# A change to a kernel

A Trainium2 kernel in raw Bass. Each change is traced through the code before it is run; then its result is given, and at the end why.

## The inputs

From the reference program:

~~~python
D_MODEL = 1024
BATCH = 1
SEQ = 256
DEPTH = 2
HEAD_DIM = 64
MIX_HALF = D_MODEL // 2
SGU_GROUPS = 4
SGU_WIDTH = MIX_HALF
SGU_GROUP_DIM = SGU_WIDTH // SGU_GROUPS
CHUNK = 128
DIFF_HEADS = MIX_HALF // (2 * HEAD_DIM)
DIFF_QK = DIFF_HEADS * 2 * HEAD_DIM
DIFF_V = DIFF_HEADS * 2 * HEAD_DIM
Q_BLOCK = 128
DIL_PAIRS = ((128, 1), (512, 4), (2048, 16))
DIL_GROUPS = len(DIL_PAIRS)
DIL_HEADS = MIX_HALF // HEAD_DIM
DIL_WIDTH = DIL_HEADS * HEAD_DIM
WIN_BLOCK = 128
CONV_WIDTH = MIX_HALF
CONV_K = 31
EVEN_IN = 2 * SGU_WIDTH + 2 * DIFF_QK + DIFF_V
ODD_IN = 2 * DIL_GROUPS * DIL_WIDTH + DIL_WIDTH + 2 * CONV_WIDTH
MIX_OUT = SGU_WIDTH + DIFF_V
N_EVEN = (DEPTH + 1) // 2
N_ODD = DEPTH // 2
N_EXPERTS = 16
N_EXPERT_GROUPS = 4
EXPERTS_PER_GROUP = N_EXPERTS // N_EXPERT_GROUPS
TOP_K = 2
EXPERT_FF = D_MODEL // 2
RMS_EPS = 1e-6
LN_EPS = 1e-5
kernel_name = 'hybrid_sgu_diffattn_dilated_conformer_moe'
~~~

The reference program's inputs, by name, type and shape:

~~~text
x: float32 [1, 256, 1024]
c: float32 [1, 1024]
norm1_g: float32 [2, 1024]
norm2_g: float32 [2, 1024]
ada_w: float32 [2, 1024, 6144]
ada_b: float32 [2, 6144]
ev_w_in: float32 [1, 1024, 2560]
ev_w_out: float32 [1, 1024, 1024]
sgu_ln_g: float32 [1, 512]
sgu_ln_b: float32 [1, 512]
sgu_w: float32 [1, 4, 128, 128]
sgu_b: float32 [1, 4, 128]
lam_q1: float32 [1, 64]
lam_k1: float32 [1, 64]
lam_q2: float32 [1, 64]
lam_k2: float32 [1, 64]
diff_subln_g: float32 [1, 128]
od_w_in: float32 [1, 1024, 4608]
od_w_out: float32 [1, 1024, 1024]
conv_w: float32 [1, 31, 512]
conv_b: float32 [1, 512]
conv_ln_g: float32 [1, 512]
conv_ln_b: float32 [1, 512]
router_w: float32 [1024, 16]
router_b: float32 [16]
moe_w_gu: float32 [2, 16, 1024, 1024]
moe_w_down: float32 [2, 16, 512, 1024]
final_g: float32 [1024]
~~~

## The kernel

This version passes the check below. Parts that the changes do not touch are left out, as marked.

~~~python
from contextlib import ExitStack
import concourse.bass as bass
from concourse import mybir
ALU = mybir.AluOpType
ACT = mybir.ActivationFunctionType
AX = mybir.AxisListType.X
F32 = mybir.dt.float32
F32R = mybir.dt.float32r
I32 = mybir.dt.int32
P = 128
D = 1024
KC = D // P
T = 2
# ... lines 14 to 16 left out
W = 512
# ... lines 18 to 33 left out
BLOCK = [(0,), (1,), (2,), (3, 4), (5,), (5,), (6, 7)] + [(k,) for k in range(8, 14)] + [(14, 15)]
# ... lines 35 to 37 left out
BLOCKS = len(BLOCK)
def columns(b):
    return [POS] if b == SECOND else list(BLOCK[b])
def body_items(ada):
    out = [("A", a) for a in (range(4) if ada else (10, 11))]
    out += [("X", 0), ("X", 1), ("D", 0), ("X", 2), ("D", 1), ("Y", 2), ("D", 2)]
    for b in range(NATURAL, BLOCKS + 1):
        if b < BLOCKS and b != SECOND:
# ... lines 46 to 48 left out
        if b < BLOCKS and b != SECOND:
# ... lines 50 to 65 left out
def y_uses():
    out = [("H", g, n) for g, n, k in FIRST_ROWS if k == 2]
    for b in range(BLOCKS):
# ... lines 69 to 71 left out
    return out + [("D", BLOCKS - 1)]
def t_uses():
    out = [("H", g, n) for g, n, k in FIRST_ROWS if k == 3]
    for b in range(BLOCKS):
# ... lines 76 to 78 left out
        if b % 2 == 1 or b == BLOCKS - 1:
            out.append(("PT", b // 2))
    return out + [("T", BLOCKS - 1)]
# ... lines 82 to 102 left out
        self.before = at // PANELS
# ... lines 104 to 132 left out
def trunk(nc, x, cols, rows, router_b, ada_w, ev_w_in, ev_w_out, sgu_w, od_w_in, od_w_out, w_gu, w_down,
          final_g, out):
    ctx = ExitStack()
    with ctx:
# ... lines 137 to 140 left out
        ring = sb("ring", [P, PANELS, KC * W])
        xs = sb("xs", [P, T, D])
        xh = sb("xh", [P, T, D])
# ... lines 144 to 152 left out
        flag = sb("flag", [P, 2], I32)
# ... lines 154 to 161 left out
        bank = [ctx.enter_context(nc.psum_tensor(f"bank{b}", [P, 512], F32)) for b in range(8)]
        mixT = xh[:, :, :].rearrange("p t (a n) -> p (t a) n", n=2 * P)
# ... lines 164 to 181 left out
        ssq, rms_t, rstd = sm(8, 2), sm(10, 2), sm(12, 2)
        shift = lambda l, s, c: mod[:, l, 24 * s + c:24 * s + c + 1]
        scale = lambda l, s, c: mod[:, l, 24 * s + 8 + c:24 * s + 9 + c]
# ... lines 185 to 231 left out
        acc_even = [gb[:, 1, 0:W], gb[:, 1, W:2 * W]]
        acc_odd = [gb[:, 0, 0:W], gb[:, 0, W:2 * W]]
        acc_experts = acc_odd + [gb[:, 1, W:2 * W], view(512, W)]
# ... lines 235 to 244 left out
        x_hi, x_lo = sb("x_hi", [P, T, D], F32R), sb("x_lo", [P, T, D], F32R)
# ... lines 246 to 251 left out
        front = [[view(o, KC * P) for o in (1024, 4096, 5120, 6144)],
                 [xh[:, 0, :], xh[:, 1, :], gb[:, 0, :], view(3072, KC * P)]]
# ... lines 254 to 263 left out
        router_sum = view(0, 2 * P)
# ... lines 265 to 280 left out
        router_part, router_out, pick_step = (sem(n) for n in ("router_part", "router_out", "pick_step"))
        quarter, xh_dve = sem("quarter"), sem("xh_dve")
# ... lines 283 to 285 left out
        x_ready, ssq_ready, pow_done, xh_ready, xT_ready = (sem(n) for n in (
            "x_ready", "ssq_ready", "pow_done", "xh_ready", "xT_ready"))
        hT_dve, hT_act = sem("hT_dve"), sem("hT_act")
# ... lines 289 to 300 left out
        lgm_ready, pr_ready, oh_ready, flag_ready = (sem(n) for n in ("lgm_ready", "pr_ready", "oh_ready", "flag_ready"))
# ... lines 302 to 308 left out
        hi_ready, lo_ready = sem("hi_ready"), sem("lo_ready")
# ... lines 310 to 315 left out
        ada_v = [ada_w[l].rearrange("(c p) (s j m) -> s j p c m", p=P, s=3, m=W) for l in range(2)]
# ... lines 317 to 323 left out
        def built(l, j):
            return (BLOCKS // 2) * l + j + 1
        def mapped(l, g):
            return len(GROUPS) * l + g + 1
        def nth(l, b):
            return BLOCKS * l + b + 1
# ... lines 330 to 343 left out
        def _(sp):
# ... lines 345 to 348 left out
            def load_pre(l):
                offs = dict(EV_ORDER if l == 0 else OD_ORDER)
                for k, (kind, n) in enumerate(PRE[l]):
# ... lines 352 to 354 left out
                    elif kind == "in":
                        src = (ev_v if l == 0 else od_v)[:, :, offs[n]:offs[n] + W]
                    else:
                        src = out_v[l][:, :, n * W:(n + 1) * W]
# ... lines 359 to 368 left out
            def load_body(l):
                e = {k: k for k in range(NATURAL)}
                for at, (kind, k) in enumerate(BODY[l]):
# ... lines 372 to 374 left out
                    if (kind, k) == ("X", NATURAL):
                        sp.wait_ge(lo_ready, 2 * (l + 1))
# ... lines 377 to 382 left out
                    if k not in e:
                        if k == NATURAL:
                            sp.wait_ge(order_ready, l + 1)
                        e[k] = sp.value_load(order[0:1, k:k + 1], min_val=0, max_val=POS - 1)
# ... lines 387 to 403 left out
            def overflow(l):
                sp.wait_ge(flag_ready, l + 1)
                over = sp.value_load(flag[0:1, l:l + 1])
                with sp.If(over > 0):
                    end = BODY_AT[l] + len(BODY[l])
                    for at in range(end - PANELS, end):
                        sp.wait_ge(panel_done[at % PANELS], at // PANELS + 1)
                    with sp.Fori(0, POS) as e:
                        sp.wait_ge(ov_pe[l], e * 20 + 1)
                        sp.dma_start(rows4(0), gu_v[l][0, e]).then_inc(ov_in[l], 16)
                        sp.dma_start(rows4(1), gu_v[l][1, e]).then_inc(ov_in[l], 16)
                        sp.dma_start(rows4(2), dn_v[l][e]).then_inc(ov_in[l], 16)
                    sp.wait_ge(ov_pe[l], 20 * POS)
            sp.dma_start(col[:, :], cols).then_inc(cols_in, 16)
            for l in range(2):
                load_pre(l)
                load_body(l)
                overflow(l)
        @block.gpsimd
        def _(pool):
# ... lines 424 to 455 left out
            roots = [(rstd, rms_t), (mv[:, 2:3], mv[:, 3:4]), (mv[:, 2:3], mv[:, 3:4]),
                     (ms4[:, 4:8], ms4[:, 0:4]), (ms4[:, 4:8], ms4[:, 0:4]), (rstd, rms_t), (rstd, rms_t),
                     (mv[:, 2:4], mv[:, 0:2]), (rstd, rms_t), (rstd, rms_t)]
            def root(n):
                to, of = roots[n]
                pool.wait_ge(pow_asked, n + 1)
                pool.tensor_tensor(to, of, minus_half.to_broadcast([P, of.shape[1]]), ALU.pow).then_inc(pow_done, 1)
            root(0)
            pool.wait_ge(sguw_in, 16)
            pool.affine_select(out=sgw, in_=sgw, compare_op=ALU.is_ge, fill=0.0, base=0,
                               pattern=[[0, 4], [-1, P]], channel_multiplier=1).then_inc(sguw_masked, 1)
            for n in range(1, 5):
                root(n)
            pool.iota(slot_no.rearrange("p (a b) -> p a b", a=2), [[0, 2], [1, SLOTS]], base=1, channel_multiplier=0,
                      allow_small_or_imprecise_dtypes=True).then_inc(slots_ready, 1)
            for at, n, base in ((0, 2, 0), (2, 1, SORTED - 1), (3, 2, 2), (5, 6, 6), (11, 2, 4)):
                pool.iota(target[:, at:at + n], [[1, n]], base=base, channel_multiplier=0,
                          allow_small_or_imprecise_dtypes=True).then_inc(slots_ready, 1)
            pool.tensor_tensor(router_pick, ident[:, 0:16], ident[:, 32:48], ALU.add).then_inc(pick_step, 1)
            pool.wait_ge(pick_step, 1)
# ... lines 476 to 490 stand in the diff
        @block.tensor
        def _(pe):
            turn, misc = Turn(), Turn()
            def take(which):
                sems = turn_free if which is turn else misc_free
                if which.n:
                    pe.wait_ge(sems, which.value())
            def give(which, ins):
                ins.then_inc(turn_full if which is turn else misc_full, 1)
                which.tick()
            def transposes(blocks, which=None, rows_=P):
                which = which or turn
                b = bank[6] if which is turn else bank[7]
                take(which)
                for k, src in enumerate(blocks):
                    ins = pe.transpose(b[:, k * P:(k + 1) * P], src, ident[:, :])
                give(which, ins)
            def norm_T(ph):
# ... lines 509 to 523 stand in the diff
                    ins.then_inc(xT_ready, 1)
                if ph == 1:
                    next_row(3)
                if ph == 3:
                    keep_busy(1, bank[6])
                if ph % 2 == 1:
                    pe.wait_ge(hT_dve, 4 * (ph + 1))
                    pe.wait_ge(hT_act, 4 * (ph + 1))
            def keep_busy(n, b=bank[5]):
                for _ in range(n):
                    pe.matmul(b[:, :], ident[:, :], ident[:, :].unsqueeze(1).to_broadcast([P, 4, P]),
                              start=True, stop=True)
            def ada_sum(acc, pl):
                take(misc)
                pe.wait_ge(panel_done[pl.slot], pl.done)
                ins = column_sums(bank[7], 0, acc, ones[:, 0:1])
                give(misc, ins)
            def column_sums(b, at, acc, one):
                for m in range(4):
                    for g in range(0, P, 32):
                        ins = pe.matmul(b[g:g + 32, at + m:at + m + 1], acc[:, m * P + g:m * P + g + 32], one,
# ... lines 545 to 588 left out
                                        ident[:, :], start=True, stop=True)
                    give(misc, ins)
            def fill(l, f, part=None):
                p = f // 2
                kind, name, _ = FILLS[l][f]
                pl = pre_place(l, (kind, name))
                banks = [fill_bank(2 * p, l), fill_bank(2 * p + 1, l)]
                tokens = kind == "out" or name in ("v", "u", "vd")
                if f % 2 == 0 and f >= 4 and part != 1:
                    pe.wait_ge(*emptied(l, f - 4))
                    pe.wait_ge(*emptied(l, f - 3))
                conv_first = l == 1 and kind == "out"
                if conv_first and name == 0 and f % 2 == 0:
                    pe.wait_ge(dout_ready, 4)
                first, last = (4, 3) if conv_first else (0, KC - 1)
                half = 1 - f % 2 if conv_first else f % 2
                x_part, w = (mixT if kind == "out" else hT), panel(pl.slot)
                if f % 2 == 0:
                    pe.wait_ge(panel_in[pl.slot], pl.landed)
                first_c = 4 * half + (2 if part == 1 else 0)
# ... lines 609 to 618 stand in the diff
                                            start=(c == first), stop=(c == last), skip_group_check=True)
                        else:
                            for m in range(2):
                                ins = pe.matmul(banks[h][:, m * 256:(m + 1) * 256],
                                                w[:, c, (2 * h + m) * P:(2 * h + m + 1) * P], x_part[:, c, :],
                                                start=(c == 0 and m == 0), stop=(c == KC - 1), skip_group_check=True)
                if f % 2 == 1 and part != 0:
                    ins.then_inc(panel_done[pl.slot], 1)
            def attention(l, g, between):
                base = 6 * (g if l == 0 else g + 1)
                q, k = qT[g % 2], kT[g % 2]
                s_, p_ = (sc, pT) if l == 0 else (sc_o, pT_o)
                todo = list(between)
                for step in ATT_PE[l]:
                    if step == "F":
                        if todo:
                            for f in todo.pop(0):
                                f()
                        continue
                    j = int(step[1])
# ... lines 639 to 785 left out
            def route(l):
# ... lines 787 to 790 left out
                ins.then_inc(router_part, 1)
# ... lines 792 to 794 left out
                pe.wait_ge(router_out, l + 1)
                for t in range(T):
                    ins = pe.matmul(bank[7][:, t * 16:(t + 1) * 16], router_sum[:, t * P:(t + 1) * P], router_pick,
# ... lines 798 to 801 left out
                keep_busy(9 - l, bank[0])
# ... lines 803 to 809 left out
                if l == 0:
                    keep_busy(1, bank[0])
# ... lines 812 to 814 left out
            def gather(b, ccs, slots, w):
                for c, cc in enumerate(ccs):
                    for t in range(T):
                        for x_part in (x_hi, x_lo):
                            ins = pe.matmul(b[:, c * w:(c + 1) * w], x_part[:, t, cc * P:(cc + 1) * P],
                                            slots[:, t, 0:w], start=(t == 0 and x_part is x_hi),
                                            stop=(t == T - 1 and x_part is x_lo))
# ... lines 822 to 840 left out
            def down(b, aT, ws, ccs=range(4)):
                r, done = SLOTS // len(ws), []
                for cc in ccs:
                    for m in range(2):
                        for i, w in enumerate(ws):
                            o, a = 64 * m + r * i, 64 * (cc // 2) + r * i
                            ins = pe.matmul(b[o:o + r, :], aT[:, cc % 2, a:a + r], w[:, cc, W * m:W * m + W],
# ... lines 848 to 860 left out
            def experts(l):
# ... lines 862 to 907 left out
                def result(b):
# ... lines 909 to 911 left out
                    if b == BLOCKS - 1:
                        pe.wait_ge(half_in, 32 * (l + 1))
                        down(to, actT[b % 2], ws, range(2))
                        ccs = range(2, 4)
                    for pl in places:
                        pe.wait_ge(panel_in[pl.slot], pl.landed)
                    done = down(to, actT[b % 2], ws, ccs)
                    for ins, pl in zip(done, places):
                        ins.then_inc(first_done if b == FIRST else panel_done[pl.slot], 1)
                def scatter(b):
                    if l == 0 and b == 0:
                        pe.wait_ge(rows_added, 1)
                    pe.wait_ge(y_free, y_at(l, "D", b))
                    if b % 2 == 0:
                        pe.wait_ge(t_free, t_at(l, "PT", b // 2))
                    for t in range(T):
                        for m in range(2):
                            ins = scatter_part(pt[b // 2 % 2], b % 2, ysb[b % 2], t, m, b == 0, b == BLOCKS - 1)
                            if b == BLOCKS - 1:
                                ins.then_inc(tail_full, 1)
                pe.wait_ge(lo_ready, 2 * (l + 1))
# ... lines 933 to 938 stand in the diff
                    if b >= 2:
                        scatter(b - 2)
                    if b >= 1:
                        rows_of(b)
                        result(b - 1)
                    if b % 2 == 1 or b == BLOCKS - 1:
                        pe.wait_ge(pg_built, built(l, b // 2))
                        slots_T(fill_t("PT", b // 2), pg[b // 2 % 2], range(2 if b % 2 else 1)).then_inc(t_full, 1)
                    up(b, 1)
                    if b == 0:
                        rows_of(b)
                turn_act(BLOCKS - 1)
# ... lines 951 to 959 stand in the diff
                        d = e * 28
                        for q in range(4):
                            pe.wait_ge(ov_dve[l], d + (7 * q + 2))
                            slots_T(bank[3], pg[0], range(1))
                            gather(bank[2], range(KC), pcur[0], SLOTS).then_inc(ov_pe[l], 1)
                            pe.wait_ge(ov_dve[l], d + (7 * q + 3))
                            pe.wait_ge(ov_in[l], e * 48 + 48)
                            gate_up(bank[0], hg[0][:, 0:4, 0:SLOTS], [chunk_of(0)], True, False)
                            gate_up(bank[0], hg[0][:, 4:8, 0:SLOTS], [chunk_of(1)], False, True)[0].then_inc(ov_pe[l], 1)
                            pe.wait_ge(ov_dve[l], d + (7 * q + 4))
                            act_T(bank[3], act_t[0]).then_inc(ov_pe[l], 1)
                            pe.wait_ge(ov_dve[l], d + (7 * q + 5))
                            down(bank[2], actT[0], [rows4(2)])[0].then_inc(ov_pe[l], 1)
                            pe.wait_ge(ov_dve[l], d + (7 * q + 6))
                            for t in range(T):
                                for m in range(2):
                                    ins = scatter_part(pt[0], 0, ysb[0], t, m, True, True)
                            ins.then_inc(ov_pe[l], 1)
                    pe.wait_ge(ov_dve[l], 28 * POS)
            pe.wait_ge(consts, 2)
            norm_T(0)
            pe.wait_ge(cact_ready, 1)
            pe.wait_ge(part_ready, 1)
            for n in (0, 1):
                ada_row(n)
                keep_busy(1)
                ada_row_sum(n)
            keep_busy(1)
# ... lines 988 to 1001 stand in the diff
            def turn_copy(dst, n):
                act.wait_ge(turn_full, turn.value(1))
                turn.tick()
                act.activation(dst, n, ACT.Copy).then_inc(turn_free, 1)
            def square(ph, k):
                t, j = (k % 2, k // 2) if ph % 2 else (k // 2, k % 2)
                to = view(2048 + W * k, W) if ph % 2 else xh[:, t, j * W:(j + 1) * W]
                return act.activation(to, xs[:, t, j * W:(j + 1) * W], ACT.Square, accum_out=ssq4[:, t, j:j + 1])
            def squares(ph):
                if ph == 0:
                    act.wait_ge(x_in, 16)
                for k in range(4):
                    if ph % 2:
                        act.wait_ge(quarter, 4 * (ph // 2) + k + 1)
                    elif ph:
                        act.wait_ge(tail_free, 4 * (ph // 2 - 1) + k + 1)
                    ins = square(ph, k)
                ins.then_inc(ssq_ready, 1)
            def high_part(t):
# ... lines 1021 to 1040 stand in the diff
                t, hs, nh, nk = att_fill(l, j)
                act.wait_ge(score_out, n + 1)
                for v, h in enumerate(heads_of(hs)):
                    slope = 2.0 ** (-2 * (h // 2 + 1)) if l == 0 else 2.0 ** -(h + 1)
                    o = s_[n % 2][:, v * nk:(v + 1) * nk]
                    ins = act.activation(o, o, ACT.Exp, scale=slope, bias=nm[:, h:h + 1], accum_out=den[:, h:h + 1])
                ins.then_inc(p_ready, 1)
            def attention(l, g, between):
                base = 6 * (g if l == 0 else g + 1)
                s_, p_ = (sc, pT) if l == 0 else (sc_o, pT_o)
                todo = list(between)
                for step in ATT_ACT[l]:
                    j = int(step[1]) if len(step) > 1 else 0
                    n, t = base + j, att_fill(l, j)[0]
                    if step == "F":
                        if todo:
                            for f in todo.pop(0):
                                f()
                    elif step[0] == "S":
                        if l == 0:
                            exps(l, n, j, s_, nm_ev[:, t, :], den_ev[:, t, :])
# ... lines 1062 to 1066 left out
            def even():
# ... lines 1068 to 1070 left out
                for h in range(2):
                    wait_fill(act, 0, 2 + h)
                    for m in range(2):
                        c = 2 * h + m
                        for k in range(2):
                            r = slice(64 * k, 64 * k + 64)
                            ins = act.activation(qz[k][r, c, :], fill_bank(2 + h, 0)[r, m * 256:(m + 1) * 256], ACT.Copy,
                                                 scale=0.125 * 4.0 ** (c + 1))
# ... lines 1079 to 1081 left out
                for h in range(2):
                    wait_fill(act, 0, 4 + h)
                    act.activation(kT[0][:, 2 * h:2 * h + 2, :], fill_bank(4 + h, 0)[:, :].rearrange("p (c n) -> p c n", c=2),
                                   ACT.Copy).then_inc(fill_act[0], 1)
                def values_out():
                    for h in range(2):
                        wait_fill(act, 0, 6 + h)
                        act.activation(vv[:, h, :], fill_bank(6 + h, 0)[:, :], ACT.Copy).then_inc(fill_act[0], 1)
                def late_row_out(j):
                    pl = pre_place(0, ("ada", j))
                    act.wait_ge(panel_done[pl.slot], pl.done)
                    act.activation(acc_of(j), bank[j % 2][:, :], ACT.Copy).then_inc(late_out, 1)
# ... lines 1094 to 1104 left out
            def empty_odd(f):
# ... lines 1106 to 1110 left out
                elif name == "v":
                    ins = act.activation(vv[:, h, :], b[:, :], ACT.Copy)
                elif name[0] == "q":
                    for m in range(2):
                        c = 2 * h + m
                        ins = act.activation(qT[int(name[1]) % 2][:, c, :], b[:, m * 256:(m + 1) * 256], ACT.Copy,
                                             scale=qscale[:, c:c + 1])
                else:
                    ins = act.activation(kT[int(name[1]) % 2][:, 2 * h:2 * h + 2, :],
                                         b[:, :].rearrange("p (c n) -> p c n", c=2), ACT.Copy)
                ins.then_inc(fill_act[1], 1)
            def odd():
# ... lines 1123 to 1127 left out
                attention(1, 0, [[], [E(10), E(11)], [], [E(12), E(13)]])
                act.wait_ge(xc_ready, 1)
                act.activation(sg, conv, ACT.Square).then_inc(sq_ready, 1)
                def conv_out():
                    act.wait_ge(xn_ready, 1)
                    for c in range(4):
                        act.activation(mixT[:, 4 + c, :], conv[:, c, :], ACT.Silu, scale=col[:, C_CLG + c:C_CLG + c + 1],
                                       bias=col[:, C_CLB + c:C_CLB + c + 1]).then_inc(dout_ready, 1)
                attention(1, 1, [[], [E(14), E(15)], [conv_out], [E(16), E(17)]])
                def group_exp():
                    act.wait_ge(ediff_ready, 1)
                    act.activation(e_od, e_od, ACT.Exp).then_inc(e_ready, 1)
                attention(1, 2, [[], [], [group_exp]])
                for t in range(T):
                    mixed_T(0, t)
            def row_out(n):
                l, a = ROUTE_ROWS[n]
                pl = body_place(l, ("A", a))
                act.wait_ge(panel_done[pl.slot], pl.done)
                act.activation(acc_experts[n % 4], ROW_BANK[n][:, :], ACT.Copy).then_inc(acc_out, 1)
# ... lines 1148 to 1154 stand in the diff
                    w = width(g)
                    for c, cc in enumerate(chunks(g, n)):
                        ins = act.activation(hg_of[g][:, cc, 0:w], bank[k][:, c * w:(c + 1) * w], ACT.Identity,
                                             scale=scale(l, 1, cc), bias=shift(l, 1, cc))
                    ins.then_inc(y_free if k == 2 else t_free, 1)
                def turn_out(kind, n, dst, w):
                    act.wait_ge(t_full, t_at(l, kind, n))
                    act.activation(dst.rearrange("p a b -> p (a b)")[:, 0:w], bank[3][:, 0:w], ACT.Copy).then_inc(t_free, 1)
                def rows_of(b):
                    for g, n, k in ROWS_AT.get(b, []):
                        if n % 2 == 0:
                            rows_in_place(g, n, k)
                rows_in_place(0, 0, 2)
                for b in range(BLOCKS):
                    if b >= 1:
                        turn_out("T", b - 1, actT[(b - 1) % 2], 256)
                        rows_of(b)
                    if b % 2 == 1 or b == BLOCKS - 1:
                        turn_out("PT", b // 2, pt[b // 2 % 2], 512 if b % 2 else 256)
                    if b >= 2:
                        act.wait_ge(act_ready, nth(l, b - 2))
                    if b == FIRST:
                        act.wait_ge(first_done, 2 * l + 1)
                    elif b < 2:
                        act.wait_ge(front_done, 2 * l + b + 1)
                    else:
                        for k in BLOCK[b]:
                            pl = body_place(l, ("Y", k))
                            act.wait_ge(panel_done[pl.slot], pl.done)
                    act.activation(sil[b % 2], bank[b % 2][:, 0:256], ACT.Silu).then_inc(sil_ready, 1)
                    if b == 0:
                        rows_of(b)
                turn_out("T", BLOCKS - 1, actT[(BLOCKS - 1) % 2], 256)
            def overflow(l):
                act.wait_ge(flag_ready, l + 1)
                over = act.value_load(flag[0:1, l:l + 1])
                with act.If(over > 0):
                    with act.Fori(0, POS) as e:
                        for q in range(4):
                            act.wait_ge(ov_pe[l], e * 20 + (5 * q + 2))
                            act.activation(sil[0], bank[0][:, 0:256], ACT.Silu).then_inc(ov_act[l], 1)
                    act.wait_ge(ov_dve[l], 28 * POS)
                    for k in range(4):
                        ins = square(2 * l + 2, k)
                    ins.then_inc(ov_act[l], 1)
            act.dma_start(xs[:, :, :], x.rearrange("(t p) d -> p t d", p=P)).then_inc(x_in, 16)
# ... lines 1201 to 1204 left out
            for l in range(2):
# ... lines 1206 to 1210 left out
                row_out(4 * l)
                row_out(4 * l + 1)
                norm(2 * l + 1)
                route(l)
                experts(l)
                squares(2 * l + 2)
                overflow(l)
            for t in range(T):
                act.wait_ge(final_ready, t + 1)
                act.dma_start(out[t * P:(t + 1) * P, :], xh[:, t, :]).then_inc(out_sem, 16)
            act.wait_ge(out_sem, 32)
        @block.vector
        def _(dve):
# ... lines 1224 to 1253 left out
            def gate_row2_out(l):
                misc_in()
                dve.tensor_copy(gb[:, 1, 0:W], bank[7 - 2 * l][:, :]).then_inc(misc_free, 1)
            def gates_out(s, halves=(0, 1)):
                for h in halves:
                    misc_in()
                    dve.tensor_copy(gb[:, s, h * W:(h + 1) * W], bank[7][:, :]).then_inc(misc_free, 1)
# ... lines 1261 to 1266 left out
            def scale_up(l, s, cs):
                o = C_NG + 8 * (2 * l + s)
                dve.wait_ge(misc_free, misc.n)
                m = mod[:, l, 24 * s + 8 + cs[0]:24 * s + 9 + cs[-1]]
                return dve.scalar_tensor_tensor(out=m, in0=m, scalar=1.0, in1=col[:, o + cs[0]:o + cs[-1] + 1],
                                                op0=ALU.add, op1=ALU.mult)
            def open_phase(ph):
                scale_up(ph // 2, ph % 2, range(8)).then_inc(x_ready, 1)
            def distances():
                rem, away = oo[:, 0:256].bitcast(I32), oo[:, 256:512]
                for k, d in ((2, 4), (3, 16)):
                    step(dve.tensor_single_scalar(rem, idx, d - 1, ALU.bitwise_and))
                    step(dve.tensor_copy(away, rem))
                    step(dve.tensor_scalar(away, away, 1.0, BIG, ALU.min, ALU.mult))
                    dve.scalar_tensor_tensor(out=dist[:, k, :], in0=dist[:, 0, :], scalar=1.0 / d, in1=away,
                                             op0=ALU.mult, op1=ALU.add).then_inc(dist_done, 1)
                    dve.wait_ge(dist_done, k - 1)
            def rstd_of(ph):
                dve.wait_ge(ssq_ready, ph + 1)
                step(dve.tensor_tensor(ssq, ssq4[:, :, 0], ssq4[:, :, 1], ALU.add))
# ... lines 1287 to 1296 stand in the diff
                                      ALU.mult, ALU.add).then_inc(hT_dve, 1)
            def norm(ph):
                l, s = ph // 2, ph % 2
                if ph:
                    rstd_of(ph)
                tile_1(ph)
# ... lines 1303 to 1310 stand in the diff
                if n >= 2 and (l == 0 or n >= 8):
                    dve.wait_ge(turn_full, at_turn_of(l, n - 2))
                o = s_[n % 2].rearrange("p (h k) -> p h k", h=nh)
                if l == 0:
                    for m in range(2):
                        b = bank[4 + m][:, 2 * P * (n % 2):2 * P * (n % 2) + 2 * P].rearrange("p (h k) -> p h k", h=nh // 2)
                        ins = dve.tensor_tensor(s_[n % 2].rearrange("p (h m k) -> p h m k", m=2, k=nk)[:, :, m, :], b,
                                                dist[:, d:d + 1, 2 * P - nk:2 * P].to_broadcast([P, nh // 2, nk]), ALU.subtract)
                    step(ins)
                else:
                    step(dve.tensor_tensor(o, bank[4 + n % 2][:, :].rearrange("p (h k) -> p h k", h=nh),
                                           dist[:, d:d + 1, 2 * P - nk:2 * P].to_broadcast([P, nh, nk]), ALU.subtract))
                m = mx[:, t, hs]
                step(dve.tensor_reduce(m, o, AX, ALU.max))
                dve.tensor_tensor(nm[:, hs], m, nslope[:, l, hs], ALU.mult).then_inc(score_out, 1)
            def at_turn_of(l, n):
                if l == 0:
                    return 1 + n + 1
                return 1 + 6 + 4 + (n - 6) + 1
            def combine(n, j):
# ... lines 1331 to 1358 left out
            def residual(l, f, k):
# ... lines 1360 to 1363 left out
                dve.tensor_tensor(tmp, fill_bank(f + k, l)[:, :], gb[:, 0, j * W:(j + 1) * W], ALU.mult).then_inc(sem_, 1)
                dve.wait_ge(sem_, n)
                xx = xs[:, t, j * W:(j + 1) * W]
                dve.tensor_tensor(xx, xx, tmp, ALU.add).then_inc(quarter, 1)
                dve.wait_ge(quarter, 4 * l + k + 1)
            def even():
# ... lines 1370 to 1375 left out
                for t in range(T):
# ... lines 1377 to 1381 left out
                    step(dve.tensor_scalar(vn[:, t, :], vg[:, t, :], mv[:, 0:1], mv[:, 2:3], ALU.subtract, ALU.mult))
# ... lines 1383 to 1386 left out
                step(dve.tensor_tensor(lam_t[:, 0:1], lam_t[:, 3:4], lam_t[:, 2:3], ALU.subtract))
# ... lines 1388 to 1431 left out
            def odd():
# ... lines 1433 to 1517 left out
                def group_weights():
                    step(dve.tensor_tensor(nmin, nm_od[:, 0, :], nm_od[:, 1, :], ALU.min))
                    step(dve.tensor_tensor(nmin, nmin, nm_od[:, 2, :], ALU.min))
                    dve.tensor_tensor(e_od, nmin.unsqueeze(1).to_broadcast([P, 3, 16]), nm_od, ALU.subtract)\
# ... lines 1522 to 1545 left out
            def route(l):
# ... lines 1547 to 1549 left out
                dve.tensor_tensor(lg, logits, one2[0].unsqueeze(2).to_broadcast([P, 2, 16]), ALU.subtract)\
# ... lines 1551 to 1615 left out
            def capacity(l):
# ... lines 1617 to 1623 left out
                dve.tensor_scalar(flag[:, l:l + 1], cmax[:, 0:1], 0.0, None, ALU.is_gt).then_inc(flag_ready, 1)
# ... lines 1625 to 1645 left out
            def rows_in_place(h, l, ccs, src, w):
                for c, cc in enumerate(ccs):
                    ins = dve.tensor_scalar(h[:, cc, 0:w], src[:, c * w:(c + 1) * w], scale(l, 1, cc), shift(l, 1, cc),
                                            ALU.mult, ALU.add)
                return ins
            def add_x(k):
                t, h = k // 2, k % 2
                xx = xs[:, t, h * W:(h + 1) * W]
                return dve.tensor_tensor(xx, bank[4 + k][:, :], xx, ALU.add)
            def experts(l):
                def activation(b):
                    dve.wait_ge(sil_ready, nth(l, b))
                    dve.tensor_tensor(act_t[b % 2], bank[b % 2][:, 256:512], sil[b % 2], ALU.mult).then_inc(act_ready, 1)
                def result(b):
                    if b == FIRST:
                        dve.wait_ge(first_done, 2 * l + 2)
                    else:
                        for k in BLOCK[b]:
                            pl = body_place(l, ("D", k))
                            dve.wait_ge(panel_done[pl.slot], pl.done)
                    dve.tensor_tensor(ysb[b % 2], bank[2][:, :], gb[:, 1, 0:W], ALU.mult).then_inc(y_free, 1)
                def rows(g, n, k):
                    dve.wait_ge(*((h_full, h_at(l, "H", g, n)) if k == 2 else (t_full, t_at(l, "H", g, n))))
                    rows_in_place(hg_of[g], l, chunks(g, n), bank[k], width(g)).then_inc(y_free if k == 2 else t_free, 1)
                rows(0, 1, 3)
                slot_gates(pg[0], rg, 0)
                capacity(l)
                if l == 1:
                    gate_row2_out(1)
                if l == 0:
                    dve.wait_ge(row_sum, 4)
                    dve.tensor_tensor(mod[:, 1, 0:16], bank[6][:, 0:16], col[:, C_ADAB + 48:C_ADAB + 64], ALU.add)\
                       .then_inc(rows_added, 1)
                for b in range(BLOCKS):
                    if b >= 2:
                        result(b - 2)
                    if b >= 1:
                        activation(b - 1)
                    for g, n, k in ROWS_AT.get(b, []):
                        if n % 2 == 1:
                            rows(g, n, k)
                    if b % 2 == 0 and b:
                        slot_gates(pg[b // 2 % 2], rgs, b // 2)
                    if b in SLOTS_AT:
                        slot_map(pcur[SLOTS_AT[b] % 2], rgs, SLOTS_AT[b])
                result(BLOCKS - 2)
                activation(BLOCKS - 1)
                dve.wait_ge(flag_ready, l + 1)
                over = dve.value_load(flag[0:1, l:l + 1])
                result(BLOCKS - 1)
                for k in range(4):
                    dve.wait_ge(tail_full, 4 * l + k + 1)
                    add_x(k).then_inc(tail_free, 1)
                return over
            def overflow(l, over):
                with dve.If(over > 0):
                    dve.wait_ge(tail_free, 4 * (l + 1))
                    with dve.Fori(0, POS) as e:
                        p, a = e * 20, e * 4
                        for q in range(4):
                            if q == 0:
                                ins = dve.tensor_copy(rcur, rover[:, :, bass.ds(e, 1)].rearrange("p t e -> p (t e)"))
                            else:
                                ins = dve.tensor_scalar(rcur, rcur, -float(SLOTS), None, ALU.add)
                            ins.then_inc(ov_dve[l], 1)
                            dve.wait_ge(ov_dve[l], e * 28 + (7 * q + 1))
                            for t in range(T):
                                dve.tensor_scalar(pcur[0][:, t, 0:SLOTS], slot_no[:, 0:SLOTS], rcur[:, t:t + 1], None,
                                                  ALU.is_equal)
                            for t in range(T):
                                ins = dve.tensor_scalar(pg[0][:, t, 0:P], slot_no, rcur[:, t:t + 1],
                                                        rg[:, 2 + t, bass.ds(e, 1)], ALU.is_equal, ALU.mult)
                            ins.then_inc(ov_dve[l], 1)
                            dve.wait_ge(ov_pe[l], p + (5 * q + 1))
                            dve.tensor_copy(pt[0][:, 0, :], bank[3][:, 0:256])
                            rows_in_place(hg[0], l, range(KC), bank[2], SLOTS).then_inc(ov_dve[l], 1)
                            dve.wait_ge(ov_act[l], a + (q + 1))
                            dve.tensor_tensor(act_t[0], bank[0][:, 256:512], sil[0], ALU.mult).then_inc(ov_dve[l], 1)
                            dve.wait_ge(ov_pe[l], p + (5 * q + 3))
                            dve.tensor_copy(actT[0].rearrange("p a b -> p (a b)"), bank[3][:, 0:256]).then_inc(ov_dve[l], 1)
                            dve.wait_ge(ov_pe[l], p + (5 * q + 4))
                            dve.tensor_tensor(ysb[0], bank[2][:, :], gb[:, 1, 0:W], ALU.mult).then_inc(ov_dve[l], 1)
                            dve.wait_ge(ov_pe[l], p + (5 * q + 5))
                            for k in range(4):
                                ins = add_x(k)
                            ins.then_inc(ov_dve[l], 1)
                    dve.wait_ge(ov_dve[l], 28 * POS)
                    dve.wait_ge(ov_act[l], 4 * POS + 1)
# ... lines 1734 to 1755 left out
            over = experts(0)
            dve.wait_ge(tail_free, 4)
            overflow(0, over)
# ... lines 1759 to 1764 left out
            over = experts(1)
            dve.wait_ge(tail_free, 8)
            overflow(1, over)
# ... lines 1768 to 1770 left out
            for t in range(T):
                dve.scalar_tensor_tensor(out=xh[:, t, :], in0=xs[:, t, :], scalar=rstd[:, t:t + 1], in1=fgrow,
# ... lines 1773 to 1802 left out
~~~

## The check

Each version is built for the chip and then run in the instruction-level simulator with its race detector on. The run must end, and the outputs must be finite and agree with the reference within bounds. A version can fail by a data race, a semaphore race, a deadlock, NaN or inf, wrong values, a read of memory that it has not written, or a refusal by the build. The simulator fills memory that was never written with NaN and refuses most reads of bytes that still belong to an earlier tile.

## Change 1, to the kernel above

~~~diff
--- before.py
+++ after.py
@@ -476,15 +476,8 @@
             pool.tensor_tensor(router_pick, router_pick, ident[:, 64:80], ALU.add).then_inc(pick_step, 1)
             pool.wait_ge(pick_step, 2)
             pool.tensor_tensor(router_pick, router_pick, ident[:, 112:128], ALU.add).then_inc(pick_step, 1)
-            def low_part(l):
-                for t in range(T):
-                    pool.wait_ge(hi_ready, 2 * l + t + 1)
-                    pool.tensor_tensor(x_lo[:, t, :], xh[:, t, :], x_hi[:, t, :].bitcast(F32), ALU.subtract)\
-                        .then_inc(lo_ready, 1)
             for n in range(5, 9):
                 root(n)
-                if n in (5, 8):
-                    low_part(n // 8)
             pool.wait_ge(front_done, 4)
             pool.dma_start(fgrow, final_g.partition_broadcast(P)).then_inc(fg_in, 16)
             root(9)
@@ -509,15 +502,14 @@
                 if ph == 1:
                     for n in range(3):
                         next_row(n)
-                if ph == 2:
-                    keep_busy(4, bank[0])
                 if ph == 3:
                     next_row(4)
                     next_row(5)
                     keep_busy(2, bank[6])
-                pe.wait_ge(xh_ready, ph + 1)
-                pe.wait_ge(xh_dve, ph + 1)
                 for b in range(4):
+                    if b % 2 == 0:
+                        pe.wait_ge(xh_ready, 2 * ph + b // 2 + 1)
+                        pe.wait_ge(xh_dve, 2 * ph + b // 2 + 1)
                     for k in range(4):
                         c, t = 2 * b + k // 2, k % 2
                         ins = pe.transpose(bank[b][:, k * P:(k + 1) * P], xh[:, t, c * P:(c + 1) * P], ident[:, :])
@@ -609,10 +601,13 @@
                 for c in range(first_c, first_c + (4 if part is None else 2)):
                     if p == 0 and l == 0 and c < 4:
                         pe.wait_ge(hT_dve, c + 1)
+                    if p == 0 and l == 0 and c >= 4:
+                        pe.wait_ge(hT_act, c - 3)
                     if p == 0 and l == 1 and c == 0:
-                        pe.wait_ge(hT_dve, 12)
-                    if p == 0 and c >= 4:
-                        pe.wait_ge(hT_act, 8 * l + c - 3)
+                        pe.wait_ge(hT_dve, 10)
+                        pe.wait_ge(hT_act, 10)
+                    if p == 0 and l == 1 and c >= 4:
+                        pe.wait_ge(hT_act if c // 2 % 2 else hT_dve, 8 + 2 * (c // 4) + c % 2 + 1)
                     for h in range(2):
                         if tokens:
                             ins = pe.matmul(banks[h][:, :], x_part[:, c, h * P:(h + 1) * P], w[:, c, :],
@@ -933,6 +928,9 @@
                 for g, n, k in FIRST_ROWS:
                     rows(g, n, k)
                 for b in range(BLOCKS):
+                    if b == BLOCKS - 3:
+                        pe.wait_ge(flag_ready, l + 1)
+                        over = pe.value_load(flag[0:1, l:l + 1])
                     up(b, 0)
                     if b >= 1:
                         turn_act(b - 1)
@@ -951,9 +949,10 @@
                 scatter(BLOCKS - 2)
                 result(BLOCKS - 1)
                 scatter(BLOCKS - 1)
-            def overflow(l):
-                pe.wait_ge(flag_ready, l + 1)
-                over = pe.value_load(flag[0:1, l:l + 1])
+                if l == 0:
+                    keep_busy(5, bank[0])
+                return over
+            def overflow(l, over):
                 with pe.If(over > 0):
                     pe.wait_ge(tail_free, 4 * (l + 1))
                     with pe.Fori(0, POS) as e:
@@ -988,14 +987,14 @@
             even()
             norm_T(1)
             route(0)
-            experts(0)
-            overflow(0)
+            over = experts(0)
+            overflow(0, over)
             norm_T(2)
             odd()
             norm_T(3)
             route(1)
-            experts(1)
-            overflow(1)
+            over = experts(1)
+            overflow(1, over)
         @block.scalar
         def _(act):
             turn = Turn()
@@ -1021,20 +1020,26 @@
                 act.activation(x_hi[:, t, :], xh[:, t, :], ACT.Copy).then_inc(hi_ready, 1)
             def norm(ph):
                 act.wait_ge(pow_done, NORM_ROOT[ph])
-                act.activation(xh[:, 0, :], xs[:, 0, :], ACT.Copy, scale=rstd[:, 0:1]).then_inc(xh_ready, 1)
+                for j in range(2):
+                    act.activation(xh[:, 0, j * W:(j + 1) * W], xs[:, 0, j * W:(j + 1) * W], ACT.Copy,
+                                   scale=rstd[:, 0:1]).then_inc(xh_ready, 1)
                 l, s = ph // 2, ph % 2
-                if ph == 1:
-                    row_out(2)
+                if s == 1:
+                    act.wait_ge(xh_ready, 2 * ph + 2)
+                    high_part(0)
                 act.wait_ge(x_ready, ph + 1)
-                for c in range(4, 8):
+                for c in ((2, 3, 6, 7) if ph else range(4, 8)):
                     act.wait_ge(xT_ready, 4 * ph + c // 2 + 1)
                     act.activation(hT[:, c, :], bank[c // 2][:, 256 * (c % 2):256 * (c % 2) + 256], ACT.Identity,
                                    scale=scale(l, s, c), bias=shift(l, s, c)).then_inc(hT_act, 1)
                 if s == 1:
+                    if ph == 1:
+                        row_out(2)
+                    act.wait_ge(xh_dve, 2 * ph + 2)
+                    high_part(1)
+                    act.wait_ge(router_part, l + 1)
+                    act.activation(router_sum, bank[6][:, 0:2 * P], ACT.Copy).then_inc(router_out, 1)
                     act.activation(sm(895, 1), ones[:, 0:1], ACT.Exp)
-                    if ph == 1:
-                        row_out(3)
-                    high_part(0)
             def mixed_T(c0, t):
                 turn_copy(mixT[:, c0:c0 + 4, t * P:(t + 1) * P], bank[6][:, :].rearrange("p (c n) -> p c n", c=4))
             def exps(l, n, j, s_, nm, den):
@@ -1148,7 +1153,8 @@
             def route(l):
                 act.wait_ge(lgm_ready, l + 1)
                 act.activation(pr, lg, ACT.Exp).then_inc(pr_ready, 1)
-                high_part(1)
+                if l == 0:
+                    row_out(3)
             def experts(l):
                 def rows_in_place(g, n, k):
                     act.wait_ge(*((h_full, h_at(l, "H", g, n)) if k == 2 else (t_full, t_at(l, "H", g, n))))
@@ -1287,10 +1293,12 @@
                 dve.tensor_scalar(rms_t, ssq, 1.0 / D, RMS_EPS, ALU.mult, ALU.add).then_inc(pow_asked, 1)
             def tile_1(ph):
                 dve.wait_ge(pow_done, NORM_ROOT[ph])
-                dve.tensor_scalar(xh[:, 1, :], xs[:, 1, :], rstd[:, 1:2], None, ALU.mult).then_inc(xh_dve, 1)
+                for j in range(2):
+                    dve.tensor_scalar(xh[:, 1, j * W:(j + 1) * W], xs[:, 1, j * W:(j + 1) * W], rstd[:, 1:2], None,
+                                      ALU.mult).then_inc(xh_dve, 1)
             def hT_rows(ph):
                 l, s = ph // 2, ph % 2
-                for c in range(4):
+                for c in ((0, 1, 4, 5) if ph else range(4)):
                     dve.wait_ge(xT_ready, 4 * ph + c // 2 + 1)
                     dve.tensor_scalar(hT[:, c, :], bank[c // 2][:, 256 * (c % 2):256 * (c % 2) + 256],
                                       scale(l, s, c), shift(l, s, c),
@@ -1303,8 +1311,10 @@
                 dve.wait_ge(x_ready, ph + 1)
                 hT_rows(ph)
                 if s == 1:
-                    dve.wait_ge(router_part, l + 1)
-                    dve.tensor_copy(router_sum, bank[6][:, 0:2 * P]).then_inc(router_out, 1)
+                    for t in range(T):
+                        dve.wait_ge(hi_ready, 2 * l + t + 1)
+                        dve.tensor_tensor(x_lo[:, t, :], xh[:, t, :], x_hi[:, t, :].bitcast(F32), ALU.subtract)\
+                           .then_inc(lo_ready, 1)
             def scores(l, n, j, s_, nm, d):
                 t, hs, nh, nk = att_fill(l, j)
                 dve.wait_ge(score_done, n + 1 if l else n + 2 - n % 2)
~~~

### Trace

1. The hunks, in order.
- Pool: `low_part` goes (hi_ready wait, x_lo write, lo_ready increment).
- PE `norm_T`: `keep_busy(4, bank[0])` at ph 2 goes; xh_ready and xh_dve are waited on twice per phase.
- PE `fill`: hT_dve and hT_act thresholds change for l=1.
- PE `experts`: the flag is loaded at b = BLOCKS-3, and five bank 0 matmuls are added for l=0; `overflow` takes `over`.
- ACT `norm`: tile 0 in halves, high_part moved, hT chunks 2,3,6,7 after ph 0, `row_out(2)` later, router_sum copied from bank 6 here.
- ACT `route`: `row_out(3)` replaces high_part(1).
- DVE: tile 1 in halves, chunks 0,1,4,5 after ph 0, x_lo computed here in place of the router copy.

2. xh counts. Each of ACT and DVE now adds 2 per phase, so the totals before phase ph are 2*ph. PE waits for `2 * ph + b // 2 + 1`. At ph=0 this is 1 at b=0 and 2 at b=2; at ph=1 it is 3 and 4; at ph=3 it is 7 and 8. Banks 0 and 1 take c = 0..3, columns 0 to 511, which is half j=0 with W=512. Banks 2 and 3 take columns 512 to 1023, j=1. Both tiles are covered because both semaphores are waited on.

3. Chunk split. For ph>0 DVE reads chunks 0,1 (bank 0) and 4,5 (bank 2); ACT reads 2,3 (bank 1) and 6,7 (bank 3). Could the two engines meet in a bank? Each bank has one reader, and the `xT_ready` wait `4 * ph + c // 2 + 1` comes after the bank's last transpose. The scales they read are behind `x_ready, ph + 1` on both engines. No bank conflict arises.

4. `fill` thresholds at l=1. After ph 0 and ph 1 each hT semaphore stands at 8. In ph 2, DVE raises 9,10 for chunks 0,1 and 11,12 for 4,5; ACT raises 9,10 for 2,3 and 11,12 for 6,7. At c=0 PE waits for 10 and 10, which covers chunks 0..3. At c=4: c//2%2 = 0, DVE, 8+2+0+1 = 11. At c=5: DVE 12. At c=6: ACT 11. At c=7: ACT 12. All match. For l=0, c=4 waits for hT_act 1 and c=7 for 4, as ph 0 keeps the old split. For odd phases `4 * (ph + 1)` is still right, since each engine still adds four.

5. x_hi and x_lo. `high_part(0)` reads xh tile 0 after `act.wait_ge(xh_ready, 2 * ph + 2)`, ACT's own second half. `high_part(1)` reads tile 1 after `xh_dve, 2 * ph + 2`. DVE waits for hi_ready 2l+t+1: 1 and 2 at l=0, 3 and 4 at l=1, which implies both the x_hi write and ACT's tile 0 write; DVE's own tile 1 write is implied through xh_dve. Three SBUF operands of one partition start are legal on DVE. At l=1 the old x_hi and x_lo were last read by PE gathers, which precede tail_full and tail_free, on which ACT and DVE have waited; the overflow branch ends with its own waits.

6. Is lo_ready still a sound signal for SP and PE? SP waits for `2 * (l + 1)` before X NATURAL, and xh is among the `front` buffers. The x_lo tile 1 follows hi_ready's second increment, which ACT issues after its chunk 7 loop with xT_ready `4 * ph + 4`. So every transpose read of xh is finished, although DVE itself waits only for bank 2. DVE's own reads end before lo_ready. The only incrementer is DVE, so no semaphore race appears.

7. Router copy. PE raises router_part after the bank 6 matmuls; ACT waits for l+1, copies into `view(0, 2 * P)`, and raises router_out, for which PE waits before the logits. A ring: DVE waits for hi_ready; ACT waits for xh_dve, already given, and for panel_done of row 2, which PE issued ahead of the transposes; PE's route waits for hT, already given by both. No cycle is visible. ACT reading fp32 PSUM is legal by the Trainium skill.

8. `row_out(2)` used to precede the hT_act increments, so PE's hT wait implied it before the route. That no longer holds. Does PE write ROW_BANK[2] in the route? If it were bank 6, only a wait in the omitted route lines would order it; if bank 7, router_out now follows `row_out(2)` on ACT. ROW_BANK is left out, so this stays a residual risk.

9. `row_out(3)` now follows lgm_ready. A wait for acc_out 4 ahead of the logits would form a cycle. The printed sums land in `bank[6][:, 0:16]`, which the router part occupies until router_out, so the sums belong after that point; whether they precede the logits is not printed. Before the change `row_out(3)` was already not ordered before the logits by router_out, since DVE gave that; so its bank was not bank 7 by implied order. acc_out still rises in order 0,1,2,3. The later lo_ready no longer implies `row_out(3)`; the sums' own wait for acc_out is unprinted.

10. PE flag. BLOCKS is 7+6+1 = 14, so the load is at b=11. DVE issues flag_ready in `capacity(l)` before its block loop, and what it needs from PE by then, the first rows included, PE issues before its own block loop. No cycle. The value is held over unrolled code to `pe.If`, as DVE already holds its own.

11. `keep_busy(5, bank[0])`. Bank 0 was last used by b=12. ACT's Silu and DVE's product of b=12 come before act_ready 13, while the last scatter needs block 13's whole chain through PE. DVE's product of block 13 is after that of block 12 in queue, and its result feeds PE's turn. So bank 0's readers are finished; overflow and the ph 2 transposes follow on PE itself.

12. Pool. roots 5 to 8 keep their pow_asked waits; the removed hi_ready wait guarded only the moved reads. The front_done wait before the fgrow DMA remains.

13. Weighing: counts, bank split and the x_lo chain close. The riskiest new access is bank 6 and the row banks after `row_out(2)` and `row_out(3)` slip; `pe.wait_ge(router_out, l + 1)` orders row 2 before the logits, and the rest hangs on omitted lines. No printed line leads to a failure, so the forecast is a pass, with a possible race or hang over the row banks as the alternative.

Verdict before the run: it passes the check (chance of passing: 77 in 100).

### Result

The version passed the check. It also gave the right result on a Trainium2 chip.

## Why change 1 passed

A near version failed with a data race:

~~~text
PsumBankConflict: PSUM bank conflict (core 0): Activation READ(bank0) and the earlier DVE READ(bank0) both use PSUM bank 0, partitions 0-31, and nothing orders them: the earlier instruction is DVE instruction #171 and engine Activation is only synchronized with DVE instructions through #169.
[cut]
~~~

From that version to this one:

~~~diff
--- before.py
+++ after.py
@@ -604,6 +604,9 @@
                     if p == 0 and l == 0 and c >= 4:
                         pe.wait_ge(hT_act, c - 3)
-                    if p == 0 and l == 1:
-                        pe.wait_ge(*((hT_act, 8 + c // 2 + 1) if c % 2 else (hT_dve, 8 + c // 2 + 1)))
+                    if p == 0 and l == 1 and c == 0:
+                        pe.wait_ge(hT_dve, 10)
+                        pe.wait_ge(hT_act, 10)
+                    if p == 0 and l == 1 and c >= 4:
+                        pe.wait_ge(hT_act if c // 2 % 2 else hT_dve, 8 + 2 * (c // 4) + c % 2 + 1)
                     for h in range(2):
                         if tokens:
@@ -1026,5 +1029,5 @@
                     high_part(0)
                 act.wait_ge(x_ready, ph + 1)
-                for c in (range(1, 8, 2) if ph else range(4, 8)):
+                for c in ((2, 3, 6, 7) if ph else range(4, 8)):
                     act.wait_ge(xT_ready, 4 * ph + c // 2 + 1)
                     act.activation(hT[:, c, :], bank[c // 2][:, 256 * (c % 2):256 * (c % 2) + 256], ACT.Identity,
@@ -1296,5 +1299,5 @@
             def hT_rows(ph):
                 l, s = ph // 2, ph % 2
-                for c in (range(0, 8, 2) if ph else range(4)):
+                for c in ((0, 1, 4, 5) if ph else range(4)):
                     dve.wait_ge(xT_ready, 4 * ph + c // 2 + 1)
                     dve.tensor_scalar(hT[:, c, :], bank[c // 2][:, 256 * (c % 2):256 * (c % 2) + 256],
~~~

The rule comes from the PSUM page of the Trainium skill: two engines must not access one bank and quadrant at once, reads against reads included. The message enforces it. Transposed chunk c lies in `bank[c // 2]`, so chunks 0 and 1 share bank 0. A split by chunk parity, which the near version used after phase 0, gives every bank two readers: DVE takes the even chunk and ACT the odd one. Both wait on the same `xT_ready` value for that bank, and nothing orders the reads.

Its run reports ACT READ(bank0) against DVE instruction #171, with ACT synchronized only through #169. The message quotes no source line; the pair is likely ACT's chunk 1 against DVE's chunk 0, in a phase after 0.

Here DVE runs `((0, 1, 4, 5) if ph else range(4))` and ACT `((2, 3, 6, 7) if ph else range(4, 8))`. DVE therefore reads banks 0 and 2, ACT banks 1 and 3. In phase 0 they read banks 0, 1 and banks 2, 3.

The new split needs matching waits in `fill` for l = 1. Both semaphores stand at 8 after two phases. Waiting for 10 on each at c = 0 covers chunks 0 to 3. The later waits are DVE 11 and 12 for chunks 4 and 5, then ACT 11 and 12 for 6 and 7.

The trace in hindsight. Step 3 decided it: it asked whether the two engines could meet in a bank and found one reader per bank. Step 4 confirmed the thresholds that follow from that split. 

Steps 8 and 9 rested on left-out lines: `ROW_BANK`, the row sums and their `acc_out` waits. Step 9's remark that row 3's bank "was not bank 7 by implied order" is a guess. Step 7 also takes from unseen lines that row 2's panel signal comes from matmuls issued before the transposes. The pass settles the doubts over a race or hang on the row banks for the simulator's checks; the chip run shows the right result there too, though not which unseen line orders those accesses.

To carry over. When PSUM evacuation is divided between ACT and DVE, map each chunk to its bank and check that no bank gets two unordered readers; then recount every wait threshold that assumed the old division.
